# A change to a kernel

A Trainium2 kernel in Tile. Each change is traced through the code before it is run; then its result is given, and at the end why.

## The inputs

From the reference program:

~~~python
D_MODEL = 1024
BATCH = 1
SEQ = 1024
DEPTH = 1
MIX_WIDTH = D_MODEL
MLSTM_WIDTH = MIX_WIDTH // 2
ATTN_WIDTH = MIX_WIDTH - MLSTM_WIDTH
MLSTM_HEADS = 4
MLSTM_HEAD_DIM = MLSTM_WIDTH // MLSTM_HEADS
MLSTM_QKV_BLOCK = 4
MLSTM_CONV = 5
MLSTM_CHUNK = 64
ATTN_HEAD_DIM = 64
ATTN_HEADS = ATTN_WIDTH // ATTN_HEAD_DIM
DILATED_PATTERNS = ((128, 1), (512, 4), (2048, 16))
ATTN_BLOCK = 64
REL_BUCKETS = 32
REL_MAX_DIST = 1024
N_EXPERTS = 16
EC_CAPACITY_FACTOR = 2
D_FF_EXPERT = 2 * D_MODEL
NORM_EPS = 1e-6
N_MOD = 6
PROJ_WIDTHS = (MLSTM_WIDTH, MLSTM_WIDTH, MLSTM_HEADS, MLSTM_HEADS, MLSTM_HEADS, MLSTM_HEADS,
               ATTN_WIDTH, ATTN_WIDTH, ATTN_WIDTH)
PROJ_TOTAL = sum(PROJ_WIDTHS)
kernel_name = "hybrid_mlstm_dilated_attn_ec_moe"
~~~

The reference program's inputs, by name, type and shape:

~~~text
x: float32 [1, 1024, 1024]
c: float32 [1, 1024]
w_ada: float32 [1, 1024, 6144]
b_ada: float32 [1, 6144]
norm1_g: float32 [1, 1024]
w_in: float32 [1, 1024, 2576]
conv_w: float32 [1, 5, 512]
conv_b: float32 [1, 512]
w_q_blk: float32 [1, 128, 4, 4]
w_k_blk: float32 [1, 128, 4, 4]
w_v_blk: float32 [1, 128, 4, 4]
b_igate: float32 [1, 2, 4]
b_fgate: float32 [1, 2, 4]
mlstm_norm_g: float32 [1, 512]
mlstm_skip: float32 [1, 512]
q_norm_g: float32 [1, 64]
k_norm_g: float32 [1, 64]
rel_bias: float32 [32, 8]
w_out: float32 [1, 1024, 1024]
norm2_g: float32 [1, 1024]
w_router: float32 [1, 1024, 16]
b_router: float32 [1, 16]
w_gate: float32 [1, 16, 1024, 2048]
w_up: float32 [1, 16, 1024, 2048]
w_down: float32 [1, 16, 2048, 1024]
~~~

## The kernel

This version passes the check below. Parts that the changes do not touch are left out, as marked.

~~~python
import math
from contextlib import ExitStack
import numpy as np
import concourse.bass as bass
import concourse.tile as tile
from concourse import mybir
from concourse.masks import make_identity
F32 = mybir.dt.float32
F32R = mybir.dt.float32r
BF16 = mybir.dt.bfloat16
I32 = mybir.dt.int32
AF = mybir.ActivationFunctionType
OP = mybir.AluOpType
AX = mybir.AxisListType
PSUM = bass.MemoryType.PSUM
P = 128
S = 1024
D = 1024
NT = S // P
KT = D // P
ML = 512
MH = 4
AH = 8
AE = 64
NE = 16
FF = 2048
PROJ = 2576
EPS = 1e-6
NEG = -1.0e30
RB = 32
REL_MAX = 1024
F1LEN = 384
F2ROW = 128
F2LEN = 7 * F2ROW
TL = F1LEN + F2LEN
OHN = TL + F2ROW
GATE0 = 1024
Q0 = 1040
RING = 10
CUTS = 3
AT = (1, 3, 5, 7)
WHOLE = {"w_gate": 4, "w_up": 4, "w_down": 0}
def _bucket(rel):
    half = RB // 2
    exact = half // 2
    n = np.abs(rel)
    ratio = np.log(np.maximum(n, 1).astype(np.float32) / np.float32(exact)) / np.float32(math.log(REL_MAX / exact))
    large = np.minimum(exact + (ratio.astype(np.float32) * np.float32(half - exact)).astype(np.int32), half - 1)
    return np.where(rel > 0, half, 0) + np.where(n < exact, n, large)
def _onehot(rel, valid):
    oh = np.zeros((RB, rel.size), np.float32)
    oh[_bucket(rel), np.arange(rel.size)] = valid
    return oh
def shape_constants():
# ... lines 55 to 66 left out
    same = ex[:, None] == ex[None, :]
    seg_c = np.stack([same & (seg[:, None] < seg[None, :]), same], axis=1).astype(np.float32)
    return {"c_seg": np.ascontiguousarray(seg_c), "c_oh": np.ascontiguousarray(oh), "c_mask": np.ascontiguousarray(np.broadcast_to(mask, (AH, mask.size)))}
def bc(ap, n, offset=0):
    return bass.AP(tensor=ap.tensor, offset=ap.offset + offset, ap=[[0, n], [1, ap.shape[-1] - offset]])
def interleave(*streams):
    live = [[0.0, n, g, w] for n, (g, w) in enumerate(streams)]
    while live:
        s = min(live, key=lambda x: (x[0], x[1]))
        try:
            s[0] += next(s[2]) * s[3]
        except StopIteration:
            live.remove(s)
class K:
    def __init__(self, ctx, tc, I, out, dbg=None):
        self.ctx, self.tc, self.nc, self.I, self.out, self.dbg = ctx, tc, tc.nc, I, out, dbg or {}
    def pool(self, name, stack, bufs=1, space=None, side=None):
        kw = dict(name=name, bufs=bufs, reuse_waits="tile")
        if space is not None:
            kw["space"] = space
        if side is not None:
            kw["side"] = side
        return stack.enter_context(self.tc.tile_pool(**kw))
    def split(self, hi, lo, src):
        self.nc.scalar.activation(hi, src, AF.Copy)
        self.nc.vector.tensor_sub(lo, src, hi)
    def rsqrt(self, pool, out, ss, n, tag):
        nc = self.nc
        shp = list(ss.shape)
        v = pool.tile(shp, F32, name=tag + "_v")
        y = pool.tile(shp, F32, name=tag + "_y")
        t = pool.tile(shp, F32, name=tag + "_t")
        nc.vector.tensor_scalar(v, ss, 1.0 / n, EPS, op0=OP.mult, op1=OP.add)
        nc.vector.tensor_scalar(y.bitcast(I32), v.bitcast(I32), -0.5, 1597463007.0, op0=OP.mult, op1=OP.add)
        for it in range(3):
            nc.vector.tensor_mul(t, y, y)
            nc.vector.scalar_tensor_tensor(t, t, -0.5, v, op0=OP.mult, op1=OP.mult)
            nc.vector.scalar_tensor_tensor(out if it == 2 else y, t, 1.5, y, op0=OP.add, op1=OP.mult)
    def consts(self):
        nc, I = self.nc, self.I
        cp = self.cp
        self.ident = cp.tile([P, P], F32, name="ident")
        make_identity(nc, self.ident)
        self.ones = cp.tile([P, P], F32, name="ones")
        nc.vector.memset(self.ones, 1.0)
        self.c_sb = cp.tile([P, KT], F32, name="c_sb")
        nc.scalar.dma_start(out=self.c_sb, in_=I["c"].rearrange("o (p k) -> p (o k)", k=KT))
        self.sc = cp.tile([P, KT], F32, name="silu_c")
        self.w4 = self.tmp.tile([P, 3, MH, 4], F32, name="w4")
# ... lines 116 to 119 left out
        self.vcols = cp.tile([P, P], F32, name="vcols")
        self.amat = self.mc.tile([P, MH, P], F32, name="amat")
        self.bdv = self.mc.tile([P, MH, P], F32, name="bdv")
        self.mask = self.mc.tile([P, 2, P], F32, name="mask")
        self.gbias = self.mc.tile([36, 2], F32, name="gbias")
        self.gqk = cp.tile([P, AE], F32, name="gqk")
        self.modc = cp.tile([P, 4 * KT], F32, name="mod_cols")
        rows = self.tmp.tile([P, P], F32, name="vrows")
        nc.vector.memset(rows, 0.0)
        at = 0
# ... lines 130 to 135 left out
    def consts2(self):
        nc = self.nc
        ps = self.psA.tile([P, 512], F32, name="pa")
        nc.tensor.transpose(ps[:, :P], self.vrows, self.ident)
        nc.vector.tensor_copy(self.vcols, ps[:, :P])
    def vcol(self, name, i, n=1):
        a = self.vec_rows[name] + i
        return self.vcols[:, a:a + n]
    def phase_start(self):
        nc, I = self.nc, self.I
        self.hp = self.pool("hT", self.st_proj, side="right")
        self.hTh = self.hp.tile([P, KT, S], F32R, name="hTh")
        self.hTl = self.hp.tile([P, KT, S], F32R, name="hTl")
        self.wp = self.pool("w_in", self.st_proj, side="right")
        wada = I["w_ada"].rearrange("(p k) (j n) -> p k j n", k=KT, j=6)
        with ExitStack() as st:
            xp = self.pool("x_in", st)
            ss = xp.tile([P, NT], F32, name="ss1")
            rs = xp.tile([P, NT], F32, name="rs1")
            xT = xp.tile([P, KT, S], F32, name="xT")
            aws, his, los = [], [], []
            def ada_load(k):
                aw = xp.tile([P, KT, 2, P], F32, name="ada_w", bufs=2)
                for j in range(2):
                    nc.sync.dma_start(out=aw[:, :, j, :], in_=wada[:, :, j, P * k:P * (k + 1)])
                aws.append(aw)
            xs = [xp.tile([P, D], F32, name="x", bufs=NT) for _ in range(NT)]
# ... lines 163 to 173 left out
            for g in range(2):
# ... lines 175 to 177 left out
                for k in range(KT):
                    ps = self.psB.tile([P, 4, P], F32, name="pb")
# ... lines 180 to 185 left out
            def ada_acc(k):
                pcs.append(None)
                if k < 2:
                    accs.append(None)
                    pcs[k] = self.psB.tile([P, 512], F32, name="pb")
# ... lines 191 to 193 left out
                else:
                    accs.append(xp.tile([P, 2, P], F32, name="ada_acc", bufs=2))
# ... lines 196 to 199 left out
            for k in range(KT):
# ... lines 201 to 207 left out
                if pc is None:
                    pc = self.psB.tile([P, 512], F32, name="pb")
                    for j in range(2):
                        nc.tensor.matmul(pc[:, j:j + 1], accs[k][:, j, :], self.ones[:, 0:1], start=True, stop=True)
                mod = xp.tile([P, 2], F32, name="mod", bufs=2)
# ... lines 213 to 225 left out
        pss.append([self.psB.tile([P, 512], F32, name="pb") for _ in range(2)])
# ... lines 227 to 229 left out
        self.og = [self.yp.tile([P, S], F32, name="og", bufs=MH + 1) for h in range(MH)]
        self.mp = self.pool("mlstm_in", self.st_mp)
        self.xm = [self.mp.tile([P, S + 4], F32, name=f"xm{h}") for h in range(MH)]
        self.gcol = self.mp.tile([P, 3, NT, 2 * MH], F32, name="gcol")
# ... lines 234 to 245 left out
        if "hTh" in self.dbg:
            nc.sync.dma_start(out=self.dbg["hTh"], in_=self.hTh.bitcast(F32))
    def ada_sum(self, acc, aw, k0=0):
        nc = self.nc
        for j in range(aw.shape[1]):
            k = k0 + j
            if k == 0:
                nc.vector.tensor_scalar(acc, aw[:, j], self.sc[:, k:k + 1], None, op0=OP.mult)
            else:
                nc.vector.scalar_tensor_tensor(acc, aw[:, j], self.sc[:, k:k + 1], acc, op0=OP.mult, op1=OP.add)
    def xps(self, t):
        if t < 2:
            return self.psA.tile([P, 512], F32, name="pa")
        return self.psB.tile([P, 512], F32, name="pb")
    def mm3_stat(self, ps, wh, wl, k):
        nc = self.nc
        for b in range(2):
            nc.tensor.matmul(ps[b], wh, self.hTh[:, k, b * 512:(b + 1) * 512], start=(k == 0), stop=False)
        for b in range(2):
            nc.tensor.matmul(ps[b], wh, self.hTl[:, k, b * 512:(b + 1) * 512], start=False, stop=False)
        for b in range(2):
            nc.tensor.matmul(ps[b], wl, self.hTh[:, k, b * 512:(b + 1) * 512], start=False, stop=(k == KT - 1))
    def w_pair(self, c0, n, q):
        nc = self.nc
        wv = self.I["w_in"].rearrange("(k p) n -> p k n", p=P)
        raw = self.wp.tile([P, 2, 512], F32, name="wraw", bufs=2)
        nc.sync.dma_start(out=raw[:, :, :n], in_=wv[:, 2 * q:2 * q + 2, c0:c0 + n])
        h = self.wp.tile([P, 2, 512], F32R, name="wh", bufs=4)
        l = self.wp.tile([P, 2, 512], F32R, name="wl", bufs=4)
        self.split(h[:, :, :n], l[:, :, :n], raw[:, :, :n])
        return [h[:, 0, :], h[:, 1, :]], [l[:, 0, :], l[:, 1, :]]
    def w_chunk(self, c0, n):
        hi, lo = [], []
        for q in range(KT // 2):
            h, l = self.w_pair(c0, n, q)
            hi += h
            lo += l
        return hi, lo
    def gates_proj(self):
        nc, wp = self.nc, self.wp
        wv = self.I["w_in"].rearrange("(k p) n -> p k n", p=P)
        with ExitStack() as st:
            gp = self.pool("w_gates", st, side="right")
            raw = gp.tile([P, KT, 16], F32, name="wg_raw")
            nc.scalar.dma_start(out=raw, in_=wv[:, :, GATE0:GATE0 + 16])
            pad = gp.tile([P, KT, P], F32, name="wg_pad")
# ... lines 292 to 294 left out
            h = gp.tile([P, KT, P], F32R, name="wg_h")
            l = gp.tile([P, KT, P], F32R, name="wg_l")
            self.split(h, l, pad)
            ps = [self.psA.tile([P, 512], F32, name="pa") for _ in range(2)]
# ... lines 299 to 301 left out
    def proj_stream(self):
        nc = self.nc
        hTh, hTl = self.hTh, self.hTl
        for c in range(3):
            hi, lo = self.w_chunk(Q0 + ML * c, ML)
            for i in range(NT):
                ps = self.psA.tile([P, 512], F32, name="pa")
# ... lines 309 to 315 left out
                ev = self.wp.tile([P, ML], F32, name="ev")
# ... lines 317 to 325 left out
    def gate_stream(self):
        nc = self.nc
        hi, lo = self.w_chunk(512, 512)
        for t in range(MH):
            ps = [self.psA.tile([P, 512], F32, name="pa") for _ in range(2)]
            for k in range(KT):
                self.mm3_stat(ps, hi[k][:, t * P:(t + 1) * P], lo[k][:, t * P:(t + 1) * P], k)
                if k % 2:
                    yield 2.6
            for b in range(2):
                s = self.wp.tile([P, 512], F32, name="ev")
                nc.scalar.activation(s, ps[b], AF.Sigmoid)
                y = self.og[t][:, b * 512:(b + 1) * 512]
                nc.vector.tensor_mul(y, y, s)
            if "ym" in self.dbg:
                nc.sync.dma_start(out=self.dbg["ym"][t * P:(t + 1) * P, :], in_=self.og[t])
    def mlstm_consts(self):
        nc, I = self.nc, self.I
# ... lines 344 to 353 left out
        bm = tp.tile([P, 32, 4], F32, name="bmask")
# ... lines 355 to 359 left out
        for h in range(MH):
            bts = []
            for q in range(3):
                dst = self.bdv[:, h, :] if q == 2 else tp.tile([P, P], F32, name="bd", bufs=2)
                nc.vector.tensor_mul(dst.rearrange("p (g j) -> p g j", j=4), bm,
                                     self.w4[:, q, h, :][:, None, :].to_broadcast([P, 32, 4]))
                if q < 2:
                    ps = self.psB.tile([P, 512], F32, name="pb")
                    nc.tensor.transpose(ps[:, :P], dst, self.ident)
                    bt = tp.tile([P, P], F32, name=f"bdT{q}")
                    nc.vector.tensor_copy(bt, ps[:, :P])
                    bts.append(bt)
            ps = self.psB.tile([P, 512], F32, name="pb")
            nc.tensor.matmul(ps[:, :P], bts[0], bts[1], start=True, stop=True)
            nc.scalar.activation(self.amat[:, h, :], ps[:, :P], AF.Copy, scale=1.0 / math.sqrt(P))
    def mlstm_gates(self):
        nc, tc, cw = self.nc, self.tc, self.cw
        R = lambda tag: cw.tile([36, S], F32, name="row_" + tag, tag=tag, bufs=self.tags[tag])
# ... lines 378 to 409 left out
        mp = cw.tile([36, NT], F32, name="mprev")
# ... lines 411 to 417 left out
        for j, x in ((0, r_), (4, wi), (1, c_), (3, ws), (2, em)):
# ... lines 419 to 426 left out
            else:
                ps = self.psB.tile([P, 512], F32, name="pb")
# ... lines 429 to 433 left out
    def mlstm_conv(self, h):
        nc = self.nc
        xm = self.xm[h]
        a = self.cw.tile([P, S], F32, name="xc", bufs=2)
        cw = lambda j: self.vcol("conv_w", 4 * j + h)
        nc.vector.tensor_scalar(a, xm[:, 0:S], cw(0), self.vcol("conv_b", h), op0=OP.mult, op1=OP.add)
        for j in range(1, 5):
            nc.vector.scalar_tensor_tensor(a, xm[:, j:j + S], cw(j), a, op0=OP.mult, op1=OP.add)
        nc.scalar.activation(a, a, AF.Silu)
        return a
    def mlstm_stream(self):
        nc, cw = self.nc, self.cw
        E1 = P + 1
        T = lambda tag, shape=None: cw.tile(shape or [P, S], F32, name="m_" + tag, tag=tag, bufs=self.tags[tag])
# ... lines 448 to 450 left out
        for h in range(MH):
            xc, xm = xcs[h], self.xm[h]
            q = T("q")
            for b in range(2):
                ps = self.psB.tile([P, 512], F32, name="pb")
# ... lines 456 to 461 left out
            for b in range(2):
                ps = self.psB.tile([P, 4, P], F32, name="pb")
# ... lines 464 to 467 left out
                ps = self.psB.tile([P, 4, P], F32, name="pb")
# ... lines 469 to 473 left out
            W, QW_, KW, DEC = [], [], [], []
            for d in range(2):
# ... lines 476 to 483 left out
                dec = cw.tile([P, NT], F32, name="dec", bufs=4)
# ... lines 485 to 491 left out
            for b in range(2):
                ps = self.psB.tile([P, 4, P], F32, name="pb")
# ... lines 494 to 505 left out
            C = [None, None]
            for s in range(NT):
                if s < NT - 1:
                    u = self.psB.tile([P, 512], F32, name="pb")
# ... lines 510 to 513 left out
                n = self.psB.tile([P, 512], F32, name="pb")
# ... lines 515 to 520 left out
                if s < NT - 1:
                    for d in range(2):
                        c = s if d == 0 else NT - 1 - s
                        cn = cw.tile([P, E1], F32, name=f"C{d}", bufs=2)
# ... lines 525 to 529 left out
                den = cw.tile([P, 2], F32, name="den", bufs=4)
# ... lines 531 to 542 left out
            ss = cw.tile([P, NT], F32, name="ss", bufs=2)
            nc.vector.tensor_reduce(ss, sq, axis=AX.X, op=OP.add)
            rs = cw.tile([P, NT], F32, name="rs", bufs=2)
# ... lines 546 to 548 left out
            for b in range(2):
                ps = self.psB.tile([P, 4, P], F32, name="pb")
# ... lines 551 to 555 left out
    def attn_tables(self):
        nc, I, tc = self.nc, self.I, self.tc
        self.tab_d = tc.dram_tile([AH, TL], F32, name="tab_d")
        tp = self.tmp
        rb = tp.tile([RB, AH], F32, name="rb")
        nc.scalar.dma_start(out=rb, in_=I["rel_bias"])
        mk = tp.tile([AH, OHN], F32, name="mk")
        nc.scalar.dma_start(out=mk, in_=I["c_mask"])
        gq = tp.tile([P, 2, AE], F32, name="gq", tag="bd", bufs=2)
        for j, n in enumerate(("q_norm_g", "k_norm_g")):
            nc.scalar.dma_start(out=gq[:, j], in_=bc(I[n].rearrange("(o e) -> o e", o=1), P))
        for c0 in range(0, OHN, 512):
            n = min(512, OHN - c0)
            oh = tp.tile([RB, 512], F32, name="oh")
            nc.scalar.dma_start(out=oh[:, :n], in_=I["c_oh"][:, c0:c0 + n])
            yield
            ps = self.psB.tile([P, 512], F32, name="pb")
# ... lines 573 to 576 left out
        m = tp.tile([AH, F2ROW], F32, name="tm")
        nc.vector.tensor_max(m, a4, a16)
        e = tp.tile([AH, 2, F2ROW], F32, name="te")
# ... lines 580 to 584 left out
        nc.vector.tensor_add(a4, e[:, 0], m)
        nc.scalar.dma_start(out=self.tab_d, in_=mk[:, :TL])
        nc.vector.scalar_tensor_tensor(self.gqk, gq[:, 0], 1.0 / math.sqrt(AE), gq[:, 1], op0=OP.mult, op1=OP.mult)
    def attn_pair_load(self, hp):
        nc = self.nc
        cols = slice(P * hp, P * (hp + 1))
        qk = self.aa.tile([P, 2, NT, P], F32, name="qk", bufs=2)
        for j in range(2):
            nc.sync.dma_start(out=qk[:, j], in_=self.qkv_d[j, :, cols].rearrange("(i p) n -> p i n", p=P))
        vd = self.qkv_d[2][:, cols]
        vn = self.aa.tile([P, NT + 1, P], F32, name="vn", bufs=2)
        nc.sync.dma_start(out=vn[0:64, 0, :], in_=vd[0:64, :])
        nc.sync.dma_start(out=vn[:, 1:NT, :], in_=vd[64:S - 64, :].rearrange("(j p) n -> p j n", p=P))
        nc.sync.dma_start(out=vn[0:64, NT, :], in_=vd[S - 64:S, :])
        vs = self.aa.tile([P, 4, 2, P], F32, name="vs", bufs=2)
        for u in range(2):
            for bl in range(2):
                nc.sync.dma_start(out=vs[64 * bl:64 * bl + 64, :, u, :],
                                  in_=vd.rearrange("(a b c) n -> b a c n", b=4, c=4)[2 * u + bl])
        tb = self.tab_d
        tabs = []
        for h in (2 * hp, 2 * hp + 1):
            raw = self.aa.tile([P, 3, 256], F32, name="t_raw", tag="qk_sq")
            nc.sync.dma_start(out=raw[:, 0], in_=bass.AP(tensor=tb.tensor, offset=tb.offset + h * TL + 1, ap=[[1, P], [1, 256]]))
            for u in range(2):
                for bl in range(2):
                    o = tb.offset + h * TL + F1LEN + (3 - 2 * bl - u) * F2ROW + 1
                    nc.sync.dma_start(out=raw[bl::2, 1 + u], in_=bass.AP(tensor=tb.tensor, offset=o, ap=[[1, 64], [F2ROW, 4], [1, 64]]))
            t1 = self.aa.tile([P, 256], F32, name="t1", bufs=4)
            t2 = self.aa.tile([P, 2, 4, 64], F32, name="t2", bufs=4)
            nc.scalar.activation(t1, raw[:, 0, ::-1], AF.Copy)
            nc.scalar.activation(t2.rearrange("p u b a -> p (u b) a"), raw[:, 1:3].rearrange("p u (b a) -> p (u b) a", a=64)[:, :, ::-1], AF.Copy)
            tabs.append((t1, t2))
        self.pairs[hp] = dict(qk=qk, vn=vn, vs=vs, tabs=tabs)
    def attn_pair_norm(self, hp):
        nc = self.nc
        qk = self.pairs[hp]["qk"]
        x = qk.rearrange("p j i (h e) -> p (j i h) e", e=AE)
        n = 2 * NT * 2
        ss = self.aa.tile([P, n], F32, name="qk_ss", bufs=2)
        for j in range(2):
            sq = self.aa.tile([P, NT, P], F32, name="qk_sq")
            nc.scalar.activation(sq, qk[:, j], AF.Square)
            nc.vector.tensor_reduce(ss[:, j * n // 2:(j + 1) * n // 2], sq.rearrange("p i (h e) -> p (i h) e", e=AE), axis=AX.X, op=OP.add)
        rs = self.aa.tile([P, n], F32, name="qk_rs", bufs=2)
        self.rsqrt(self.aa, rs, ss, AE, "qkn")
        for j in (1, 0):
            y = x[:, j * n // 2:(j + 1) * n // 2, :]
            nc.vector.tensor_mul(y, y, rs[:, j * n // 2:(j + 1) * n // 2, None].to_broadcast([P, n // 2, AE]))
        nc.gpsimd.tensor_mul(y, y, self.gqk[:, None, :].to_broadcast([P, n // 2, AE]))
    def attn_pair_T(self, hp):
        nc, aw = self.nc, self.aw
        qk = self.pairs[hp]["qk"]
        T = [(aw.tile([P, S], F32R, name="qT", bufs=4), aw.tile([P, S], F32R, name="kTh", bufs=4),
              aw.tile([AE, S], F32R, name="kTl", bufs=4)) for _ in range(2)]
        self.pairs[hp]["T"] = T
        for b in range(2):
            t = slice(b * 512, (b + 1) * 512)
            for j in (1, 0):
                ps = self.ptp.tile([P, 4, P], F32, name="tp")
                for i in range(4):
                    nc.tensor.transpose(ps[:, i, :], qk[:, j, 4 * b + i, :], self.ident)
                pf = ps.rearrange("p a b -> p (a b)")
                for z in range(2):
                    qT, kh, kl = T[z]
                    x = pf[AE * z:AE * (z + 1)]
                    if j == 0:
                        nc.scalar.activation(qT[:AE, t], x, AF.Copy)
                        nc.vector.tensor_sub(qT[AE:, t], x, qT[:AE, t])
                    else:
                        nc.scalar.activation(kh[:AE, t], x, AF.Copy)
                        nc.scalar.activation(kh[AE:, t], x, AF.Copy)
                        nc.vector.tensor_sub(kl[:, t], x, kh[:AE, t])
                yield 0.9
    def attn_cols(self, order, i):
        if order == 0:
            return (64, 256) if i == 0 else (0, 192) if i == NT - 1 else (0, 256)
        return (0, 256)
    def attn_A(self, u):
        nc, aw, st = self.nc, self.aw, self.st
        h, order, g = u["h"], u["order"], u["g"]
        pr = self.pairs[h // 2]
        qT, kh, kl = pr["T"][h % 2]
        q8 = qT.rearrange("p (n u c) -> p c u n", u=2, c=4)
        t1, t2 = pr["tabs"][h % 2]
        kh4 = kh.rearrange("p (a b c) -> p c b a", b=4, c=4)
        kl4 = kl.rearrange("p (a b c) -> p c b a", b=4, c=4)
        sp = self.psp.tile([P, 2, 256], F32, name="sp")
        u["p"] = pt = [aw.tile([P, 256], F32, name="p", bufs=6) for _ in range(2)]
        for j in range(2):
            i = 2 * g + j
            if order == 0:
                w0 = min(max(P * i - 64, 0), S - 256)
                ql, kwh, kwl = qT[:, i * P:(i + 1) * P], kh[:, w0:w0 + 256], kl[:, w0:w0 + 256]
            else:
                ql, kwh, kwl = q8[:, i // 2, i % 2], kh4[:, i // 2], kl4[:, i // 2]
            nc.tensor.matmul(sp[:, j, :], ql, kwh, start=True, stop=False)
            nc.tensor.matmul(sp[:, j, :], ql[:AE], kwl, start=False, stop=True)
        for j in range(2):
            i = 2 * g + j
            c0, c1 = self.attn_cols(order, i)
            s0 = 64 if order == 0 and i == NT - 1 else 0
            tab = t1 if order == 0 else t2[:, i % 2].rearrange("p b a -> p (b a)")
            nc.vector.tensor_tensor_reduce(pt[j][:, c0:c1], sp[:, j, s0:s0 + c1 - c0], tab[:, c0:c1], -1.0, -NEG, OP.add, OP.min,
                                           st[:, order, 0, i, h:h + 1])
        for j in range(2):
            i = 2 * g + j
            c0, c1 = self.attn_cols(order, i)
            nc.scalar.activation(pt[j][:, c0:c1], pt[j][:, c0:c1], AF.Exp, bias=st[:, order, 0, i, h:h + 1], scale=-1.0, accum_out=st[:, order, 1, i, h:h + 1])
    def attn_B(self, u):
        nc, aw = self.nc, self.aw
        order, g, pt = u["order"], u["g"], u["p"]
        tp = self.ptp.tile([P, 2, 2, P], F32, name="tp")
        u["ts"] = ts = aw.tile([P, 2, 2, P], F32, name="pT", bufs=3)
# ... lines 699 to 706 left out
        A = slice(0, P)
# ... lines 708 to 718 left out
    def attn_C(self, us):
        nc = self.nc
        hp, order, g = us[0]["h"] // 2, us[0]["order"], us[0]["g"]
        pair = self.pairs[hp]
        op = self.pop.tile([P, 512], F32, name="op")
# ... lines 724 to 740 left out
    def attn_merge(self, hp, psum):
# ... lines 742 to 744 left out
        x = mg.tile([P, NT, 2, 2], F32, name="st_out")
# ... lines 746 to 748 left out
        y = mg.tile([P, NT, 2, 2], F32, name="st_in")
        nc.sync.dma_start(out=y, in_=sd.rearrange("(i p) q h -> p i q h", p=P))
        for _ in range(4):
# ... lines 752 to 754 left out
        T = lambda n: mg.tile([P, NT, 2], F32, name=n)
        M, l, l_ = T("mM"), T("ml"), T("ml2")
        e = mg.tile([P, 2, 2, NT], F32, name="me")
# ... lines 758 to 770 left out
        ps = psum()
        nc.tensor.transpose(ps[:32, :P], e.rearrange("p o h i -> p (o h i)"), self.ident)
        w = mg.tile([32, P], F32, name="mw")
# ... lines 774 to 777 left out
        for o in range(2):
            t = self.m1.tile([P, S], F32, name="wb", tag="xin", bufs=2)
# ... lines 780 to 782 left out
        for _ in range(4):
# ... lines 784 to 792 left out
    def phase_attn(self, st):
        self.aw = aw = self.pool("attn_work", st, side="right")
# ... lines 795 to 797 left out
        self.st = self.yap.tile([P, 2, 2, NT, AH], F32, name="stats")
        self.O2 = {}
        psum = lambda: self.ptp.tile([P, 512], F32, name="tp")
        for _ in self.attn_pair_T(0):
            pass
        units = [dict(h=2 * hp + z, order=o, g=g) for hp in range(AH // 2) for o in range(2) for g in range(4) for z in range(2)]
        n = len(units)
        side = []
        for s in range(n + 3):
            if s < n:
                u = units[s]
                if s % 16 == 0:
                    self.O2[s // 16] = self.m1.tile([P, S], F32, name="O2", tag="xTh", bufs=2)
                if s % 16 == 2 and s // 16 < 3:
                    self.attn_pair_norm(s // 16 + 1)
                if s % 16 == 4 and s // 16 < 2:
                    self.attn_pair_load(s // 16 + 2)
                if s % 16 == 8 and s // 16 < 3:
                    side.append(self.attn_pair_T(s // 16 + 1))
                self.attn_A(u)
            if s == 48:
                side.append(self.ada_rows(aw, psum))
            if 0 <= s - 2 < n:
                self.attn_B(units[s - 2])
# ... lines 822 to 833 left out
    def ada_stream(self):
        nc = self.nc
        wada = self.I["w_ada"].rearrange("(p k) n -> p k n", k=KT)
        for q in range(2 * KT):
            c = (KT + q) * 256
            acc = self.cw.tile([P, 256], F32, name="ada_acc2")
            for k in range(0, KT, 2):
                aw = self.cw.tile([P, 2, 256], F32, name="ada_w2", bufs=3)
# ... lines 842 to 845 left out
            ps = self.psB.tile([P, 512], F32, name="pb")
# ... lines 847 to 850 left out
    def ada_rows(self, pool, psum):
        nc, I = self.nc, self.I
        rows = self.rp.tile([P, 3 * D], F32, name="rows")
        self.gate2 = self.m1.tile([P, D], F32, name="gate2")
        g2 = self.aa.tile([P, D], F32, name="g2row", tag="qk_sq")
        nc.scalar.dma_start(out=g2, in_=bc(I["norm2_g"].rearrange("(o n) -> o n", o=1), P))
        for c in range(8):
            t = slice(c * 512, (c + 1) * 512)
            col = pool.tile([P, 4, P], F32, name="col_b")
            nc.gpsimd.tensor_copy(col, self.modc[:, 4 * c:4 * c + 4][:, :, None].to_broadcast([P, 4, P]))
            yield
            ps = psum()
            for j in range(4):
                nc.tensor.matmul(ps[:, j * P:(j + 1) * P], col[:, j], self.ident, start=True, stop=True)
            if c // 2 == 2:
                nc.vector.scalar_tensor_tensor(rows[:, t], ps, 1.0, g2[:, (c % 2) * 512:(c % 2 + 1) * 512], op0=OP.add, op1=OP.mult)
            else:
                dst = self.gate2[:, (c % 2) * 512:(c % 2 + 1) * 512] if c >= 6 else rows[:, t]
                nc.scalar.activation(dst, ps, AF.Copy)
            yield
        self.gate1, self.B2, self.A2 = (rows[:, j * D:(j + 1) * D] for j in range(3))
    def route_consts(self, ps):
        nc, I, rt = self.nc, self.I, self.rt
        self.iota1 = rt.tile([P, P], F32, name="iota1")
        nc.gpsimd.iota(self.iota1, pattern=[[1, P]], base=1, channel_multiplier=0, allow_small_or_imprecise_dtypes=True)
        self.segm = rt.tile([P, 2, P], F32, name="segm")
        nc.scalar.dma_start(out=self.segm, in_=I["c_seg"])
        self.lg = rt.tile([P, NT, NE], F32, name="logits")
        self.aff = rt.tile([P, NT, 32], F32, name="aff")
        nc.gpsimd.memset(self.aff, 0.0)
        self.affT = rt.tile([P, 2, P], F32, name="affT")
        self.R = rt.tile([P, NT, NE, 5], BF16, name="route_rhs")
        col = rt.tile([P, NE], F32, name="iota_p")
# ... lines 884 to 887 left out
        wr = rt.tile([P, KT, NE], F32, name="w_router", tag="r_work", bufs=2)
        nc.scalar.dma_start(out=wr, in_=I["w_router"].rearrange("(k p) e -> p k e", p=P))
        br = rt.tile([P, NE], F32, name="b_router", tag="iota_p")
        nc.scalar.dma_start(out=br, in_=bc(I["b_router"].rearrange("(o n) -> o n", o=1), P))
        ac = rt.tile([P, KT], F32, name="a2_col")
        nc.vector.scalar_tensor_tensor(ac, self.modc[:, 2 * KT:3 * KT], 1.0, self.vcol("norm2_g", 0, KT), op0=OP.add, op1=OP.mult)
        self.wra = rt.tile([P, KT, NE], F32, name="wra")
        nc.vector.tensor_mul(self.wra, wr, ac[:, :, None].to_broadcast([P, KT, NE]))
        for k in range(KT):
            col = rt.tile([P, P], F32, name="col_b2", tag="bit_a", bufs=2)
# ... lines 898 to 900 left out
        self.brow = rt.tile([P, NE], F32, name="brow")
        nc.vector.tensor_add(self.brow, ps[:, :NE], br)
        yield
    def out_tail(self, i, x1, ss):
        nc, m1 = self.nc, self.m1
        s = m1.tile([P, 1], F32, name="s2", bufs=2)
        nc.vector.tensor_add(s, ss[:, 0, i:i + 1], ss[:, 1, i:i + 1])
        rs = m1.tile([P, 1], F32, name="rs2", bufs=NT)
        self.rsqrt(m1, rs, s, D, "n2")
        h2 = m1.tile([P, D], F32, name="h2", tag="xin", bufs=2)
# ... lines 911 to 921 left out
        hT = m1.tile([P, KT, P], F32, name="x1T", tag="xTh", bufs=2)
        for b in range(2):
            ps = self.psm.tile([P, 4, P], F32, name="pm")
# ... lines 925 to 928 left out
        ps = self.psm.tile([P, 512], F32, name="pm")
# ... lines 930 to 933 left out
    def phase_out(self):
        nc, I, tc, m1 = self.nc, self.I, self.tc, self.m1
        psum = lambda: self.psm.tile([P, 512], F32, name="pm")
# ... lines 937 to 939 left out
        ss = m1.tile([P, 2, NT], F32, name="ss2")
        with ExitStack() as st:
            wo = self.pool("w_out", st, side="right")
            W, mh, raw = [], [], []
            def w_load(k):
                raw.append(self.rp.tile([P, D], F32, name="wo_raw", bufs=2))
                nc.sync.dma_start(out=raw[-1], in_=wv[:, k, :])
            def prep(k):
# ... lines 948 to 952 left out
                wh, wl = (wo.tile([P, D], F32R, name=f"wo{n}{k}") for n in "hl")
# ... lines 954 to 957 left out
                h = wo.tile([P, S], F32R, name=f"mix{k}")
                l = (self.yp if k < MH else self.yap).tile([P, S], F32R, name="mix_l", tag="og" if k < MH else "ya", bufs=MH + 1)
                self.split(h, l, src[k])
                mh.append((h, l))
            def mm(ps, i, c, k):
                t, n = slice(i * P, (i + 1) * P), slice(c * 512, (c + 1) * 512)
                wh, wl = W[k]
                h, l = mh[k]
                nc.tensor.matmul(ps, h[:, t], wh[:, n], start=(k == 0), stop=False)
                nc.tensor.matmul(ps, h[:, t], wl[:, n], start=False, stop=False)
                nc.tensor.matmul(ps, l[:, t], wh[:, n], start=False, stop=(k == KT - 1))
            X = {}
            def x_load(i):
                X[i] = wo.tile([P, D], F32, name="xres", bufs=4)
                nc.sync.dma_start(out=X[i], in_=I["x"][i * P:(i + 1) * P, :])
            def epilogue(i, c, ps):
                x, t = X[i][:, c * 512:(c + 1) * 512], slice(c * 512, (c + 1) * 512)
                nc.vector.tensor_add(x, ps, x)
                sq = self.rp.tile([P, 512], BF16, name="sq2", tag="wo_raw", bufs=2)
                nc.scalar.activation(sq, x, AF.Square, accum_out=ss[:, c, i:i + 1])
                nc.sync.dma_start(out=self.out[i * P:(i + 1) * P, t], in_=x)
                if "x1" in self.dbg:
                    nc.sync.dma_start(out=self.dbg["x1"][i * P:(i + 1) * P, t], in_=x)
# ... lines 981 to 1007 left out
            def pump(n):
                for _ in range(n):
                    if side and next(side[0], 1):
                        side.pop(0)
            def finish(i, when):
                g = self.out_tail(i, X[i], ss)
                next(g)
                at(when[0], lambda: (next(g), x_load(i + 4) if i < 4 else None))
                at(when[1], lambda: next(g))
# ... lines 1017 to 1044 left out
            for x in side:
                for _ in x:
                    pass
    def bitonic(self, a, b, rows):
        nc = self.nc
        d = P // 2
# ... lines 1051 to 1061 left out
    def route_sort(self, i0, n):
# ... lines 1063 to 1067 left out
        rows = slice(r0, r0 + 32 * n)
        mx = rt.tile([P, 4], F32, name="r_mx", bufs=2)[:, :n]
# ... lines 1070 to 1072 left out
        sm = rt.tile([P, 4], F32, name="r_sm", bufs=2)[:, :n]
# ... lines 1074 to 1079 left out
        ps = self.psm.tile([P, 512], F32, name="pm")
# ... lines 1081 to 1083 left out
        w = rt.tile([P, 2, 64], F32, name="r_work", bufs=2)[rows]
        t = rt.tile([P, 2, 64], F32, name="r_top", bufs=2)[rows]
# ... lines 1086 to 1094 left out
        a = rt.tile([P, P], F32, name="bit_a", bufs=2)
        b = rt.tile([P, P], F32, name="bit_b", bufs=2)
# ... lines 1097 to 1117 left out
    def route_gates(self):
        nc, R = self.nc, self.R
        aff = self.aff[:, :, 0:NE]
        x = self.rt.tile([P, NT, NE], F32, name="r_part", tag="bit_b", bufs=2)
        nc.gpsimd.tensor_copy(R[:, :, :, 2], aff)
        nc.gpsimd.tensor_sub(x, aff, R[:, :, :, 2])
        nc.gpsimd.tensor_copy(R[:, :, :, 3], x)
        nc.gpsimd.tensor_sub(R[:, :, :, 4], x, R[:, :, :, 3])
    def route_select(self):
        nc, rt = self.nc, self.rt
        for _ in self.route_sort(6, 2):
            pass
        self.route_gates()
        thr = rt.tile([P, 1], F32, name="thr")
# ... lines 1132 to 1134 left out
        m = self.m2.tile([P, 4, P], F32, name="sel", tag="y")
        nc.vector.tensor_scalar(m[:, 0:2], self.affT, thr, None, op0=OP.is_gt)
        nc.vector.tensor_scalar(m[:, 2:4], self.affT, thr, None, op0=OP.is_equal)
        cnt = rt.tile([P, 4], F32, name="r_cnt")
        nc.vector.tensor_reduce(cnt, m, axis=AX.X, op=OP.add)
        cum = rt.tile([P, 4], F32, name="r_cum")
# ... lines 1141 to 1144 left out
        ps = self.psm.tile([P, 512], F32, name="pm")
        nc.tensor.matmul(ps[:, :4], self.segm[:, 0], cnt, start=True, stop=False)
        nc.tensor.matmul(ps[:, :4], self.segm[:, 1], cum, start=False, stop=True)
        base = rt.tile([P, 4], F32, name="r_base")
        nc.vector.tensor_copy(base, ps[:, :4])
        sc = self.m2.tile([P, 4, P], F32, name="r_scan", tag="hid")
# ... lines 1151 to 1154 left out
        ps = self.psm.tile([P, 4, P], F32, name="pm")
        for g in range(2):
            nc.tensor.transpose(ps[:, g], sc[:, g], self.ident)
        self.slot = rt.tile([P, NT, 32], F32, name="slot")
        nc.vector.tensor_copy(self.slot, ps[:, 0:2].rearrange("p g (s e) -> p (g s) e", e=32))
    def route_expert(self, e, psum):
        nc, rt = self.nc, self.rt
        oh = self.m2.tile([P, NT, P], BF16, name="oh", bufs=2)
        sl = self.slot[:, :, e]
        self.tc.keep_in_program_order(nc.vector.tensor_tensor(oh, self.iota1[:, None, :].to_broadcast([P, NT, P]), sl[:, :, None].to_broadcast([P, NT, P]), OP.is_equal))
        ps = psum()
        for i in range(NT):
            nc.tensor.matmul(ps[:, :5], oh[:, i], self.R[:, i, e], start=(i == 0), stop=(i == NT - 1))
        idx = rt.tile([P, 1], I32, name="idx", bufs=3)
        rg = rt.tile([P, 5], F32, name="rg", bufs=3)
# ... lines 1170 to 1172 left out
        xin = self.m1.tile([P, D], F32, name="xin", bufs=2)
        nc.gpsimd.indirect_dma_start(out=xin, out_offset=None, in_=self.h2_d,
                                     in_offset=bass.IndirectOffsetOnAxis(ap=idx[:, :1], axis=0))
        return dict(idx=idx, gate=rg[:, 0:1], xin=xin)
    def pieces(self):
        for e in range(NE):
            for name, x in (("w_gate", e), ("w_up", e), ("w_down", e - 1)):
                if x >= 0:
                    yield from ((name, x, i) for i in range(8))
        yield from (("w_down", NE - 1, i) for i in range(8))
    def feed(self, queue=None):
        name, e, i = next(self.flow, (None, 0, 0))
        if name:
            t = self.ring.tile([P, FF], F32, name="w")
            w = self.I[name][e]
            k = w.shape[0] // P
            dma = (queue or self.nc.sync).dma_start(out=t.rearrange("p (a n) -> p a n", a=k // 8),
                                                    in_=w.rearrange("(p k) n -> p k n", k=k)[:, i * k // 8:(i + 1) * k // 8, :])
            if queue:
                self.tc.keep_in_program_order(dma)
            self.fed.append((t, WHOLE.get(name) == i))
    def cut(self):
# ... lines 1195 to 1199 left out
        else:
            h = self.m2.tile([P, FF], F32R, name="wh", bufs=CUTS)
            l = self.m2.tile([P, FF], F32R, name="wl", bufs=CUTS)
# ... lines 1203 to 1206 left out
    def mm(self, xs, n, first, last):
        nc = self.nc
        w, l = self.ready.pop(0)
        (xf, xh, xl), ps = xs, n
        N = len(ps) * 512
# ... lines 1212 to 1220 left out
    def expert_xT(self, u, b, psum):
        nc = self.nc
        if b == 0:
            u["xT"] = (self.m2.tile([P, 2, P], F32, name="xTf"), self.m1.tile([P, KT, P], F32R, name="xTh", bufs=2),
                       self.m2.tile([P, KT, P], F32R, name="xTl"))
        f, h, l = u["xT"]
        ps = psum()
# ... lines 1228 to 1233 left out
    def expert_up(self, u, name, psum):
        nc = self.nc
        f, h, l = u["xT"]
        ps = u["ps_" + name] = [psum() for _ in range(4)]
        j = int(name == "w_up")
        for k in range(KT):
            self.mm((f[:, j:j + 1], h[:, k:k + 1], l[:, k:k + 1]), ps, k == 0, k == KT - 1)
            yield k
    def expert_hT(self, u, b, psum):
        nc = self.nc
        h = self.m2.tile([P, 4, P], F32R, name="hTh", bufs=4)
        l = self.m2.tile([P, 4, P], F32R, name="hTl", bufs=4)
        ps = psum()
# ... lines 1247 to 1249 left out
        if b == WHOLE["w_down"] // 2:
            u["hTf"] = f = self.m2.tile([P, 2, P], F32, name="hTf")
# ... lines 1252 to 1254 left out
    def expert_down(self, u, psum):
        nc = self.nc
        ps = [psum() for _ in range(2)]
# ... lines 1258 to 1262 left out
        y = self.m2.tile([P, D], F32, name="y")
# ... lines 1264 to 1268 left out
    def phase_experts(self):
        nc = self.nc
        sets = [lambda: self.psx.tile([P, 512], F32, name="px"), lambda: self.psy.tile([P, 512], F32, name="py")]
        self.flow, self.fed, self.ready = self.pieces(), [], []
        for _ in range(RING - 2):
            self.feed()
        u = self.route_expert(0, sets[1])
        for _ in range(2):
            self.feed(nc.gpsimd)
        for _ in range(CUTS - 1):
# ... lines 1279 to 1282 left out
        for e in range(NE):
            X, Y = sets[e % 2], sets[1 - e % 2]
# ... lines 1285 to 1288 left out
            u["hid"] = hid = self.m2.tile([P, FF], F32, name="hid")
# ... lines 1290 to 1308 left out
        for _ in self.expert_down(p, Y):
            pass
def body(tc, I, out, dbg=None, stop=None):
    with ExitStack() as ctx:
# ... lines 1313 to 1323 left out
        k.qkv_d = tc.dram_tile([3, S, ML], F32, name="qkv_d")
# ... lines 1325 to 1331 left out
        k.ya = [k.yap.tile([P, S], F32, name="ya", bufs=MH + 1) for i in range(MH)]
        st_r, st_aa = ExitStack(), ExitStack()
        k.aa = k.pool("attn_in", st_aa)
        k.pairs = {}
        gs = k.gate_stream()
        for _ in range(4):
            next(gs)
        k.attn_pair_load(0)
        for _ in range(4):
            next(gs)
        k.attn_pair_norm(0)
        k.attn_pair_load(1)
        for _ in gs:
# ... lines 1345 to 1372 left out
_INS = ["x", "c", "w_ada", "b_ada", "norm1_g", "w_in", "conv_w", "conv_b", "w_q_blk", "w_k_blk", "w_v_blk",
        "b_igate", "b_fgate", "mlstm_norm_g", "mlstm_skip", "q_norm_g", "k_norm_g", "rel_bias", "w_out",
        "norm2_g", "w_router", "b_router", "w_gate", "w_up", "w_down"]
_SQUEEZE = {n for n in _INS if n not in ("c", "rel_bias")}
def arrays_of(inputs):
    a = {}
    for n in _INS:
        v = np.ascontiguousarray(inputs[n])
        a[n] = v.reshape(v.shape[1:]) if n in _SQUEEZE else v
    a.update(shape_constants())
    return a
def kernel(**inputs):
    import concourse.bacc as _bacc
    from concourse.bass_utils import run_bass_kernel_spmd as _run
    nc = _bacc.Bacc("TRN2", target_bir_lowering=False, num_devices=1)
    arrays = {f"in_{n}_dram": a for n, a in arrays_of(inputs).items()}
    I = {n[3:-5]: nc.dram_tensor(n, a.shape, mybir.dt.from_np(a.dtype), kind="ExternalInput").ap() for n, a in arrays.items()}
    out = nc.dram_tensor("out_0_dram", (S, D), F32, kind="ExternalOutput").ap()
    with tile.TileContext(nc) as tc:
        body(tc, I, out)
    r = _run(nc, [arrays], core_ids=[0])
    return r.results[0]["out_0_dram"].reshape(1, S, D)
~~~

## The check

Each version is built for the chip and then run in the instruction-level simulator with its race detector on. The run must end, and the outputs must be finite and agree with the reference within bounds. A version can fail by a data race, a semaphore race, a deadlock, NaN or inf, wrong values, a read of memory that it has not written, or a refusal by the build. The simulator fills memory that was never written with NaN and refuses most reads of bytes that still belong to an earlier tile. Tile gives a tile its slot at its first write; tiles of one tag take their slots in the order in which the code first writes them, while other ready work may be reordered; a deadlock over slots is found when the kernel is built.

## Change 1, to the kernel above

~~~diff
--- before.py
+++ after.py
@@ -585,37 +585,41 @@
         nc.vector.tensor_add(a4, e[:, 0], m)
         nc.scalar.dma_start(out=self.tab_d, in_=mk[:, :TL])
         nc.vector.scalar_tensor_tensor(self.gqk, gq[:, 0], 1.0 / math.sqrt(AE), gq[:, 1], op0=OP.mult, op1=OP.mult)
-    def attn_pair_load(self, hp):
-        nc = self.nc
-        cols = slice(P * hp, P * (hp + 1))
-        qk = self.aa.tile([P, 2, NT, P], F32, name="qk", bufs=2)
+    def attn_load_qk(self, hp):
+        nc = self.nc
+        qk = self.aa.tile([P, 2, NT, P], F32, name="qk")
         for j in range(2):
-            nc.sync.dma_start(out=qk[:, j], in_=self.qkv_d[j, :, cols].rearrange("(i p) n -> p i n", p=P))
-        vd = self.qkv_d[2][:, cols]
-        vn = self.aa.tile([P, NT + 1, P], F32, name="vn", bufs=2)
+            nc.sync.dma_start(out=qk[:, j], in_=self.qkv_d[j, :, P * hp:P * (hp + 1)].rearrange("(i p) n -> p i n", p=P))
+        self.pairs[hp] = dict(qk=qk)
+    def attn_load_1(self, hp):
+        nc, tb = self.nc, self.tab_d
+        vd = self.qkv_d[2][:, P * hp:P * (hp + 1)]
+        vn = self.aa.tile([P, NT + 1, P], F32, name="vn")
         nc.sync.dma_start(out=vn[0:64, 0, :], in_=vd[0:64, :])
         nc.sync.dma_start(out=vn[:, 1:NT, :], in_=vd[64:S - 64, :].rearrange("(j p) n -> p j n", p=P))
         nc.sync.dma_start(out=vn[0:64, NT, :], in_=vd[S - 64:S, :])
-        vs = self.aa.tile([P, 4, 2, P], F32, name="vs", bufs=2)
+        raw = self.aa.tile([P, 2, 256], F32, name="t_raw", tag="qk_sq")
+        t1 = self.aa.tile([P, 2, 256], F32, name="t1")
+        nc.sync.dma_start(out=raw, in_=bass.AP(tensor=tb.tensor, offset=tb.offset + 2 * hp * TL + 1, ap=[[1, P], [TL, 2], [1, 256]]))
+        nc.scalar.activation(t1, raw[:, :, ::-1], AF.Copy)
+        self.pairs[hp].update(vn=vn, t1=t1)
+    def attn_load_2(self, hp):
+        nc, tb = self.nc, self.tab_d
+        vd = self.qkv_d[2][:, P * hp:P * (hp + 1)]
+        raw = self.aa.tile([P, 2, 2, 256], F32, name="t_raw2", tag="qk_sq")
+        t2 = self.aa.tile([P, 2, 2, 4, 64], F32, name="t2")
+        for z in range(2):
+            for u in range(2):
+                for bl in range(2):
+                    o = tb.offset + (2 * hp + z) * TL + F1LEN + (3 - 2 * bl - u) * F2ROW + 1
+                    nc.sync.dma_start(out=raw[bl::2, z, u], in_=bass.AP(tensor=tb.tensor, offset=o, ap=[[1, 64], [F2ROW, 4], [1, 64]]))
+        vs = self.aa.tile([P, 4, 2, P], F32, name="vs")
         for u in range(2):
             for bl in range(2):
                 nc.sync.dma_start(out=vs[64 * bl:64 * bl + 64, :, u, :],
                                   in_=vd.rearrange("(a b c) n -> b a c n", b=4, c=4)[2 * u + bl])
-        tb = self.tab_d
-        tabs = []
-        for h in (2 * hp, 2 * hp + 1):
-            raw = self.aa.tile([P, 3, 256], F32, name="t_raw", tag="qk_sq")
-            nc.sync.dma_start(out=raw[:, 0], in_=bass.AP(tensor=tb.tensor, offset=tb.offset + h * TL + 1, ap=[[1, P], [1, 256]]))
-            for u in range(2):
-                for bl in range(2):
-                    o = tb.offset + h * TL + F1LEN + (3 - 2 * bl - u) * F2ROW + 1
-                    nc.sync.dma_start(out=raw[bl::2, 1 + u], in_=bass.AP(tensor=tb.tensor, offset=o, ap=[[1, 64], [F2ROW, 4], [1, 64]]))
-            t1 = self.aa.tile([P, 256], F32, name="t1", bufs=4)
-            t2 = self.aa.tile([P, 2, 4, 64], F32, name="t2", bufs=4)
-            nc.scalar.activation(t1, raw[:, 0, ::-1], AF.Copy)
-            nc.scalar.activation(t2.rearrange("p u b a -> p (u b) a"), raw[:, 1:3].rearrange("p u (b a) -> p (u b) a", a=64)[:, :, ::-1], AF.Copy)
-            tabs.append((t1, t2))
-        self.pairs[hp] = dict(qk=qk, vn=vn, vs=vs, tabs=tabs)
+        nc.scalar.activation(t2.rearrange("p z u b a -> p (z u b) a"), raw.rearrange("p z u (b a) -> p (z u b) a", a=64)[:, :, ::-1], AF.Copy)
+        self.pairs[hp].update(vs=vs, t2=t2)
     def attn_pair_norm(self, hp):
         nc = self.nc
         qk = self.pairs[hp]["qk"]
@@ -635,8 +639,8 @@
     def attn_pair_T(self, hp):
         nc, aw = self.nc, self.aw
         qk = self.pairs[hp]["qk"]
-        T = [(aw.tile([P, S], F32R, name="qT", bufs=4), aw.tile([P, S], F32R, name="kTh", bufs=4),
-              aw.tile([AE, S], F32R, name="kTl", bufs=4)) for _ in range(2)]
+        kl = aw.tile([P, S], F32R, name="kTl", bufs=2)
+        T = [(aw.tile([P, S], F32R, name="qT", bufs=4), aw.tile([P, S], F32R, name="kTh", bufs=4), kl) for _ in range(2)]
         self.pairs[hp]["T"] = T
         for b in range(2):
             t = slice(b * 512, (b + 1) * 512)
@@ -646,15 +650,16 @@
                     nc.tensor.transpose(ps[:, i, :], qk[:, j, 4 * b + i, :], self.ident)
                 pf = ps.rearrange("p a b -> p (a b)")
                 for z in range(2):
-                    qT, kh, kl = T[z]
-                    x = pf[AE * z:AE * (z + 1)]
+                    qT, kh, _ = T[z]
+                    own, other = slice(AE * z, AE * (z + 1)), slice(AE * (1 - z), AE * (2 - z))
+                    x = pf[own]
                     if j == 0:
-                        nc.scalar.activation(qT[:AE, t], x, AF.Copy)
-                        nc.vector.tensor_sub(qT[AE:, t], x, qT[:AE, t])
+                        nc.scalar.activation(qT[own, t], x, AF.Copy)
+                        nc.vector.tensor_sub(qT[other, t], x, qT[own, t])
                     else:
-                        nc.scalar.activation(kh[:AE, t], x, AF.Copy)
-                        nc.scalar.activation(kh[AE:, t], x, AF.Copy)
-                        nc.vector.tensor_sub(kl[:, t], x, kh[:AE, t])
+                        nc.scalar.activation(kh[own, t], x, AF.Copy)
+                        nc.scalar.activation(kh[other, t], x, AF.Copy)
+                        nc.vector.tensor_sub(kl[own, t], x, kh[own, t])
                 yield 0.9
     def attn_cols(self, order, i):
         if order == 0:
@@ -666,7 +671,7 @@
         pr = self.pairs[h // 2]
         qT, kh, kl = pr["T"][h % 2]
         q8 = qT.rearrange("p (n u c) -> p c u n", u=2, c=4)
-        t1, t2 = pr["tabs"][h % 2]
+        z = slice(AE * (h % 2), AE * (h % 2 + 1))
         kh4 = kh.rearrange("p (a b c) -> p c b a", b=4, c=4)
         kl4 = kl.rearrange("p (a b c) -> p c b a", b=4, c=4)
         sp = self.psp.tile([P, 2, 256], F32, name="sp")
@@ -679,12 +684,12 @@
             else:
                 ql, kwh, kwl = q8[:, i // 2, i % 2], kh4[:, i // 2], kl4[:, i // 2]
             nc.tensor.matmul(sp[:, j, :], ql, kwh, start=True, stop=False)
-            nc.tensor.matmul(sp[:, j, :], ql[:AE], kwl, start=False, stop=True)
+            nc.tensor.matmul(sp[:, j, :], ql[z], kwl[z], start=False, stop=True)
         for j in range(2):
             i = 2 * g + j
             c0, c1 = self.attn_cols(order, i)
             s0 = 64 if order == 0 and i == NT - 1 else 0
-            tab = t1 if order == 0 else t2[:, i % 2].rearrange("p b a -> p (b a)")
+            tab = pr["t1"][:, h % 2] if order == 0 else pr["t2"][:, h % 2, i % 2].rearrange("p b a -> p (b a)")
             nc.vector.tensor_tensor_reduce(pt[j][:, c0:c1], sp[:, j, s0:s0 + c1 - c0], tab[:, c0:c1], -1.0, -NEG, OP.add, OP.min,
                                            st[:, order, 0, i, h:h + 1])
         for j in range(2):
@@ -800,6 +805,7 @@
         psum = lambda: self.ptp.tile([P, 512], F32, name="tp")
         for _ in self.attn_pair_T(0):
             pass
+        self.attn_load_qk(1)
         units = [dict(h=2 * hp + z, order=o, g=g) for hp in range(AH // 2) for o in range(2) for g in range(4) for z in range(2)]
         n = len(units)
         side = []
@@ -808,12 +814,17 @@
                 u = units[s]
                 if s % 16 == 0:
                     self.O2[s // 16] = self.m1.tile([P, S], F32, name="O2", tag="xTh", bufs=2)
-                if s % 16 == 2 and s // 16 < 3:
-                    self.attn_pair_norm(s // 16 + 1)
-                if s % 16 == 4 and s // 16 < 2:
-                    self.attn_pair_load(s // 16 + 2)
-                if s % 16 == 8 and s // 16 < 3:
-                    side.append(self.attn_pair_T(s // 16 + 1))
+                hp = s // 16
+                if s % 16 == 4 and hp:
+                    self.attn_load_2(hp)
+                if s % 16 == 2 and hp < 3:
+                    self.attn_pair_norm(hp + 1)
+                if s % 16 == 8 and hp < 3:
+                    side.append(self.attn_pair_T(hp + 1))
+                if s % 16 == 13 and hp < 2:
+                    self.attn_load_qk(hp + 2)
+                if s % 16 == 12 and hp < 3:
+                    self.attn_load_1(hp + 1)
                 self.attn_A(u)
             if s == 48:
                 side.append(self.ada_rows(aw, psum))
@@ -852,10 +863,11 @@
         nc, I = self.nc, self.I
         rows = self.rp.tile([P, 3 * D], F32, name="rows")
         self.gate2 = self.m1.tile([P, D], F32, name="gate2")
-        g2 = self.aa.tile([P, D], F32, name="g2row", tag="qk_sq")
-        nc.scalar.dma_start(out=g2, in_=bc(I["norm2_g"].rearrange("(o n) -> o n", o=1), P))
         for c in range(8):
             t = slice(c * 512, (c + 1) * 512)
+            if c // 2 == 2:
+                g2 = self.aa.tile([P, 512], F32, name="g2row", tag="qk_sq")
+                nc.scalar.dma_start(out=g2, in_=bc(I["norm2_g"].rearrange("(o n) -> o n", o=1), P, (c % 2) * 512)[:, :512])
             col = pool.tile([P, 4, P], F32, name="col_b")
             nc.gpsimd.tensor_copy(col, self.modc[:, 4 * c:4 * c + 4][:, :, None].to_broadcast([P, 4, P]))
             yield
@@ -863,7 +875,7 @@
             for j in range(4):
                 nc.tensor.matmul(ps[:, j * P:(j + 1) * P], col[:, j], self.ident, start=True, stop=True)
             if c // 2 == 2:
-                nc.vector.scalar_tensor_tensor(rows[:, t], ps, 1.0, g2[:, (c % 2) * 512:(c % 2 + 1) * 512], op0=OP.add, op1=OP.mult)
+                nc.vector.scalar_tensor_tensor(rows[:, t], ps, 1.0, g2, op0=OP.add, op1=OP.mult)
             else:
                 dst = self.gate2[:, (c % 2) * 512:(c % 2 + 1) * 512] if c >= 6 else rows[:, t]
                 nc.scalar.activation(dst, ps, AF.Copy)
@@ -1336,11 +1348,12 @@
         gs = k.gate_stream()
         for _ in range(4):
             next(gs)
-        k.attn_pair_load(0)
+        k.attn_load_qk(0)
+        k.attn_load_1(0)
         for _ in range(4):
             next(gs)
         k.attn_pair_norm(0)
-        k.attn_pair_load(1)
+        k.attn_load_2(0)
         for _ in gs:
             pass
         k.st_proj.close()
~~~

### Trace

**Step 1. The diff in order.**
- `attn_pair_load` splits into `attn_load_qk`, `attn_load_1` (`vn`, `t1`) and `attn_load_2` (`vs`, `t2`). `qk`, `vn` and `vs` fall from `bufs=2` to the pool's 1. `t1` becomes `[P,2,256]` and `t2` `[P,2,2,4,64]`, each one slot. The staging tiles use tag `qk_sq`.
- `attn_pair_T`: one `kTl` of `[P,S]` serves both heads, `bufs=2`. The hi/lo halves follow `own`/`other`.
- `attn_A`: `ql[z]`, `kwl[z]`, and tables from `pr["t1"]`, `pr["t2"]`.
- `phase_attn`: new load schedule, at s%16 = 4, 12, 13.
- `ada_rows`: `g2` becomes two 512-column tiles, at c = 4 and 5.
- `body`: loads for pair 0 are spread, and the load of pair 1 is gone.

**Step 2. Are the table reads the same bytes?** For `t1`, the source is `offset=tb.offset + 2 * hp * TL + 1, ap=[[1, P], [TL, 2], [1, 256]]`. Head z adds TL, which equals the old `h * TL + 1`. The largest index within a row is 1+127+255 = 383, below `F1LEN` = 384. The destination is `[128,2,256]`, and `raw[:, :, ::-1]` reverses only the last axis. For `t2`, `(2 * hp + z) * TL` equals the old h. Each DMA fills 64 partitions of `raw[bl::2, z, u]` with 256 values, and the eight of them cover all of (z,u,parity). Both sides of the ACT copy have shape [128,16,64] in z,u,b order. `attn_A` reads `[:, h % 2, i % 2]`, which is z then u. Values are unchanged.

**Step 3. Does the split still compute the same product?** Take z=1. Then own = 64:128 and other = 0:64. `qT[own]` is the rounded x, `qT[other]` is x minus that, and both halves of `kh` hold rounded k. The 128-row matmul gives q_hi·k_hi + q_lo·k_hi. The second uses `ql[z]` = rows 64:128 = q_hi against `kwl[z]` = rows 64:128, which `tensor_sub(kl[own, t], x, kh[own, t])` wrote for z=1. For z=0 it is the old layout. Both b halves run, so every row and column of `qT`, `kh` and `kl` is written. Order 1: `kl4[:, i // 2]` is [128,4,64], and `[z]` takes 64 partitions. Operands of the matmul both start at partition 64, a legal row tile according to the Trainium skill's TensorE page.

**Step 4. Vector operands and PSUM row tiles.** `tensor_sub(qT[other, t], x, qT[own, t])` has one PSUM and one SBUF input, both starting at the same partition, so there is no pair of SBUF inputs in different quadrants. The PSUM page warns that two row tiles of one tiling mode may collide in one bank. Within `sp` the order is full 128 rows, rows 64:128, full, rows 64:128. A full matmul occupies all rows, and only one 64-row tile position appears per `sp` tile, since one head owns it. Two concurrent distinct 64-row tiles in one bank do not occur. `start=True` for j=1 clears the bank's bits only after group j=0 has stopped.

**Step 5. `qk` with one slot.** Pair 0 is loaded in `body`, normalised, and transposed in full by `for _ in self.attn_pair_T(0): pass`. Then `attn_load_qk(1)` writes the slot, after the last reader in code order. Norm(1) is at s=2, and T(1) joins `side` at s=8. `attn_load_qk(2)` comes at s=13. T(1) reads `qk` in four pieces, each before its yield. If `side` advances one step per s from 8, the reads are issued at 8, 9, 10, 11, or at 9 to 12 if pumped first, both before 13. A slower pump would leave a reader of the old tile behind the new tile's write. The pump is in lines 822 to 833, which are left out, as is any placement of `attn_merge` ahead of T. This stays open. For the next pair the numbers are norm at 18, T from 24, load of pair 3 at 29, norm(3) at 34, T(3) from 40. No load follows it.

**Step 6. `vn` and `t1`.** Order 0 units are s%16 = 0..7. `attn_A` is at s, `attn_B` at s-2, and the loop's `n + 3` puts the last stage at s-3, so the last order 0 consumer comes at 10. `attn_load_1(hp+1)` at 12 follows it. First use of pair 1's `t1` is at s=16. That `attn_C` takes `vn` only for order 0 is in left-out lines; the shapes (`NT + 1` windows against 4 dilated classes in `vs`) fit that.

**Step 7. `vs` and `t2`.** Order 1 units are 8..15, and their last `attn_C` is at 18. `attn_load_2(1)` comes at s=20, before the first `t2` read at s=24. The middle trip is last C at 34, load at 36, use at 40. The last is 50, 52, 56. Pair 0 is loaded in `body` before `phase_attn`. Pairs 1, 2 and 3 each get `update` after `attn_load_qk` has made the dict: pair 1 before the loop, 2 at 13 against load_1 at 28, 3 at 29 against 44. No missing key.

**Step 8. Tag `qk_sq`, one slot.** In `body`: t_raw, its ACT copy, two `sq`, t_raw2, its copy, with each reader coded before the next writer. In the loop: `sq` at 2, t_raw2 at 4, t_raw at 12, again closed within one call. Only `g2` spans a yield. Does `attn_load_2(3)` at s=52 fall between its DMA and its reader? `ada_rows` joins at s=48. Chunks 0 to 3 take 8 yields, so c=4 begins with the ninth `next`. At one step per s that is s=56, past 52, and no later user of the tag is printed in the loop. With two steps per s, the ninth and tenth `next` both fall at s=52, after `attn_load_2(3)` coded earlier in that iteration. Both rates avoid an interleaving. The c=5 tile is written after c=4's reader.

**Step 9. `g2` contents.** `bc(..., P, 512)[:, :512]` has length 1024-512 = 512 and starts at column 512. For c=4 the offset is 0 and the slice cuts 1024 to 512. The multiply reads all of `g2`, the same columns as before.

**Step 10. `T` slots and space.** `kTl` needs one tile per pair, and two slots cover pairs hp and hp+1. T(2) starts at s=24, after the last `attn_A` of pair 0 at 15. Space only falls: `kTl` from four 4 KiB slots to two, and `qk`, `vn`, `vs`, `t1`, `t2` halve. The largest `qk_sq` tile stays at 4 KiB (`sq`; `t_raw2` is 4 KiB too).

**Step 11. Weighing.** Nothing printed fails. The riskiest new access is `attn_load_qk(hp + 2)` at s%16 = 13 into the single `qk` slot. It is closed by T's four pieces beginning at 8 if the unseen pump keeps one step per s. Step 13, rather than 12, is consistent with that count. The forecast is a pass, with a slot deadlock as the main alternative.

Verdict before the run: it passes the check (chance of passing: 80 in 100).

### Result

The version passed the check.

## Why change 1 passed

A near version deadlocked:

~~~text
DeadlockException: Deadlock detected!
Tile col_b2_5644 (needed by I-5645, InstTensorCopy from kernel.py::909) is waiting for a slot of tag 'bit_a' of pool 'route' (bufs=2); all of that tag's slots are held by col_b2_5545, col_b2_5607.
Tile wo_raw_5472 (needed by I-5473, InstDMACopy from kernel.py::957) is waiting for a slot of tag 'wo_raw' (without tag= or offset=, a tile's tag is its name) of pool 'rows' (bufs=2); all of that tag's slots are held by wo_raw_5448, wo_raw_5450.
Tile t_raw2_5028 (needed by I-5030, InstDMACopy from kernel.py::615) is waiting for a slot of tag 'qk_sq' of pool 'attn_in' (bufs=1); all of that tag's slots are held by g2row_4935.
[cut]
~~~

From that version to this one:

~~~diff
--- before.py
+++ after.py
@@ -864,8 +864,9 @@
         rows = self.rp.tile([P, 3 * D], F32, name="rows")
         self.gate2 = self.m1.tile([P, D], F32, name="gate2")
-        g2 = self.aa.tile([P, D], F32, name="g2row", tag="qk_sq")
-        nc.scalar.dma_start(out=g2, in_=bc(I["norm2_g"].rearrange("(o n) -> o n", o=1), P))
         for c in range(8):
             t = slice(c * 512, (c + 1) * 512)
+            if c // 2 == 2:
+                g2 = self.aa.tile([P, 512], F32, name="g2row", tag="qk_sq")
+                nc.scalar.dma_start(out=g2, in_=bc(I["norm2_g"].rearrange("(o n) -> o n", o=1), P, (c % 2) * 512)[:, :512])
             col = pool.tile([P, 4, P], F32, name="col_b")
             nc.gpsimd.tensor_copy(col, self.modc[:, 4 * c:4 * c + 4][:, :, None].to_broadcast([P, 4, P]))
@@ -875,5 +876,5 @@
                 nc.tensor.matmul(ps[:, j * P:(j + 1) * P], col[:, j], self.ident, start=True, stop=True)
             if c // 2 == 2:
-                nc.vector.scalar_tensor_tensor(rows[:, t], ps, 1.0, g2[:, (c % 2) * 512:(c % 2 + 1) * 512], op0=OP.add, op1=OP.mult)
+                nc.vector.scalar_tensor_tensor(rows[:, t], ps, 1.0, g2, op0=OP.add, op1=OP.mult)
             else:
                 dst = self.gate2[:, (c % 2) * 512:(c % 2 + 1) * 512] if c >= 6 else rows[:, t]
~~~

The place most likely to break is tag `qk_sq`, one slot, shared by `attn_load_2` and `ada_rows`. A tile keeps its slot until its last reader, and tiles of one tag take it in code order. The task's rules give the order; the message gives "(bufs=1)".

`ada_rows` joins `side` at s = 48, and its first `next` writes the near version's `g2` before `for c in range(8)`. Its readers stand in chunks 4 and 5, the tenth and twelfth `next`. `attn_load_2(3)` at s = 52 comes before them at one or two advances per step. The message shows it: `t_raw2_5028` waits for `qk_sq`, "held by g2row_4935". Likely the late reader of `g2` is itself queued behind attention units that need `t2`, which closes the circle; the printed part of the message does not name that link.

Here the load stands under `if c // 2 == 2:`, with its one reader a single yield later. At one advance per step chunk 4 starts at s = 56. At two, its load and multiply both fall in s = 52, after `attn_load_2(3)` in that iteration. The offset `(c % 2) * 512` keeps the same columns.

On a chip. No chip run of this version is shown, and a pass in the simulator leaves that open.

The trace in hindsight. The forecast was right. Step 8 decided it: it asked whether `attn_load_2(3)` at s = 52 falls between the load of `g2` and its reader, and its counts (ninth `next`, s = 56, or ninth and tenth at 52) recount correctly. Step 5 rested on the unseen pump for `qk`, and steps 6 and 7 on left-out `attn_C` lines for `vn` and `vs`; the pass settles that these single slots cause no deadlock in this build, though not the pump's exact rate. The trace did not say why such an interleaving would close a circle, likely through `t2`.

To carry over. When a one-slot tag is shared between a generator and code that runs beside it, count the `next` calls from the generator's tile write to its last reader, and check that no other writer of the tag is issued between them.
